# Final output rows of two latent blocks by early store plus DMA accumulate, with a reordered kernel tail and one load semaphore per input block

A Trainium2 kernel in raw Bass, reviewed for correctness before it was run.

## The reference

~~~python
import math
import jax, jax.numpy as jnp
from jax import lax
import numpy as np
D_MODEL = 1024
BATCH = 1
SEQ = 128
DEPTH = 1
DEC_BATCH = 1
DEC_SEQ = 512
PAST_LEN = 128
GRID_W = 64
N_HEADS = 4
D_QK = 64
D_V = 128
ATTN_W = N_HEADS * D_V
CONV_W = D_MODEL - ATTN_W
CONV_K = 3
IN_W = 3 * ATTN_W + 3 * CONV_W
N_GROUPS = 4
EXP_PER_GROUP = 4
N_EXPERTS = N_GROUPS * EXP_PER_GROUP
TOP_K = 2
D_EXPERT = 512
ROPE_BASE = 10000.0
Q_BLOCK = 128
EPS = 1e-6
kernel_name = "hymba_diffattn_shortconv_hiermoe_dit_step"
def rmsnorm(x, g):
    xf = x.astype(jnp.float32)
    y = xf * lax.rsqrt(jnp.mean(xf * xf, axis=-1, keepdims=True) + EPS)
    return (y * g.astype(jnp.float32)).astype(x.dtype)
def adaln(cond, w_mod, b_mod):
    m = jnp.einsum('nd,de->ne', jax.nn.silu(cond), w_mod) + b_mod
    return jnp.split(m[:, None, :], 6, axis=-1)
def axial_rope_tables(L):
    n_rows = L // GRID_W
    row = jnp.repeat(jnp.arange(n_rows), GRID_W).astype(jnp.float32)
    col = jnp.tile(jnp.arange(GRID_W), n_rows).astype(jnp.float32)
    nf = D_QK // 4
    inv = ROPE_BASE ** (-jnp.arange(nf, dtype=jnp.float32) / nf)
    ar = row[:, None] * inv
    ac = col[:, None] * inv
    ang = jnp.concatenate([ar, ar, ac, ac], axis=-1)
    return jnp.cos(ang), jnp.sin(ang)
def apply_axial_rope(x, cos, sin):
    x4 = x.reshape(x.shape[:-1] + (2, 2, D_QK // 4))
    rot = jnp.stack([-x4[..., 1, :], x4[..., 0, :]], axis=-2).reshape(x.shape)
    c = cos[:, None, :]
    s = sin[:, None, :]
    return (x.astype(jnp.float32) * c + rot.astype(jnp.float32) * s).astype(x.dtype)
def diff_attention(q, k, v, lam):
    B, H, Lq, _ = q.shape
    nb = Lq // Q_BLOCK
    scale = 1.0 / math.sqrt(D_QK)
    qb = q.reshape(B, H, nb, Q_BLOCK, 2 * D_QK).transpose(2, 0, 1, 3, 4)
    k1, k2 = k[..., :D_QK], k[..., D_QK:]
    def block(qi):
        s1 = jnp.einsum('bhqd,bhkd->bhqk', qi[..., :D_QK], k1).astype(jnp.float32) * scale
        s2 = jnp.einsum('bhqd,bhkd->bhqk', qi[..., D_QK:], k2).astype(jnp.float32) * scale
        p = jax.nn.softmax(s1, axis=-1) - lam * jax.nn.softmax(s2, axis=-1)
        return jnp.einsum('bhqk,bhkd->bhqd', p.astype(v.dtype), v)
    o = lax.map(block, qb)
    return o.transpose(1, 2, 0, 3, 4).reshape(B, H, Lq, D_V)
def short_conv(u, w):
    return lax.conv_general_dilated(
        u, w[:, None, :].astype(u.dtype), window_strides=(1,), padding=((1, 1),),
        dimension_numbers=('NWC', 'WIO', 'NWC'), feature_group_count=u.shape[-1])
def token_mixer(h, p, lam, lam_init, rope, ctx_kv):
    B, L, _ = h.shape
    z = jnp.einsum('bld,de->ble', h, p['w_in'])
    q, k, v, gb, gc, u = jnp.split(
        z, [ATTN_W, 2 * ATTN_W, 3 * ATTN_W, 3 * ATTN_W + CONV_W, 3 * ATTN_W + 2 * CONV_W], axis=-1)
    q = q.reshape(B, L, N_HEADS, 2, D_QK).transpose(0, 2, 1, 3, 4)
    k = k.reshape(B, L, N_HEADS, 2, D_QK).transpose(0, 2, 1, 3, 4)
    v = v.reshape(B, L, N_HEADS, D_V).transpose(0, 2, 1, 3)
    if rope is not None:
        q = apply_axial_rope(q, rope[0], rope[1])
        k = apply_axial_rope(k, rope[0], rope[1])
    q = q.reshape(B, N_HEADS, L, 2 * D_QK)
    k = k.reshape(B, N_HEADS, L, 2 * D_QK)
    if ctx_kv is not None:
        k_all = jnp.concatenate([ctx_kv[0].astype(k.dtype), k], axis=2)
        v_all = jnp.concatenate([ctx_kv[1].astype(v.dtype), v], axis=2)
    else:
        k_all, v_all = k, v
    o = diff_attention(q, k_all, v_all, lam)
    o = rmsnorm(o, p['subln_g']) * (1.0 - lam_init)
    o = o.transpose(0, 2, 1, 3).reshape(B, L, ATTN_W)
    y_conv = gb * short_conv(gc * u, p['conv_w'])
    out = jnp.einsum('ble,ed->bld', jnp.concatenate([o, y_conv], axis=-1), p['w_o'])
    return out, k, v
def hier_moe(h, p):
    B, L, D = h.shape
    t = h.reshape(B * L, D)
    pg = jax.nn.softmax(jnp.einsum('td,dg->tg', t, p['w_rg']).astype(jnp.float32), axis=-1)
    g_sel = jnp.argmax(pg, axis=-1)
    p_sel = jnp.max(pg, axis=-1, keepdims=True)
    le = jnp.einsum('td,de->te', t, p['w_re']).astype(jnp.float32).reshape(-1, N_GROUPS, EXP_PER_GROUP)
    le_sel = jnp.einsum('tg,tge->te', jax.nn.one_hot(g_sel, N_GROUPS, dtype=jnp.float32), le)
    wt, idx = lax.top_k(jax.nn.softmax(le_sel, axis=-1), TOP_K)
    wt = wt / jnp.sum(wt, axis=-1, keepdims=True) * p_sel
    eidx = g_sel[:, None] * EXP_PER_GROUP + idx
    gate = jnp.sum(jax.nn.one_hot(eidx, N_EXPERTS, dtype=jnp.float32) * wt[..., None], axis=1)
    y = jnp.zeros((B * L, D), jnp.float32)
    for e in range(N_EXPERTS):
        a = jax.nn.silu(t @ p['w_eg'][e]) * (t @ p['w_eu'][e])
        y = y + gate[:, e:e + 1] * (a @ p['w_ed'][e]).astype(jnp.float32)
    return y.astype(h.dtype).reshape(B, L, D)
def layer(x, mod, p, lam, lam_init, rope, ctx_kv):
    shift1, scale1, gate1, shift2, scale2, gate2 = mod
    h = rmsnorm(x, p['g_pre1']) * (1 + scale1) + shift1
    out, k, v = token_mixer(h, p, lam, lam_init, rope, ctx_kv)
    x = x + gate1 * rmsnorm(out, p['g_post1'])
    h = rmsnorm(x, p['g_pre2']) * (1 + scale2) + shift2
    x = x + gate2 * rmsnorm(hier_moe(h, p), p['g_post2'])
    return x, k, v
def setup_inputs(seed: int = 0) -> dict:
    key = jax.random.key(seed)
    ks = jax.random.split(key, 26)
    def nrm(k, shape, s):
        return jax.random.normal(k, shape, jnp.float32) * s
    D = D_MODEL
    return {
        "x_prompt": nrm(ks[0], (BATCH, SEQ, D), 1.0),
        "x_sample": nrm(ks[1], (DEC_BATCH, DEC_SEQ, D), 1.0),
        "cache_k": nrm(ks[2], (DEC_BATCH, DEPTH, N_HEADS, PAST_LEN, 2 * D_QK), 1.0),
        "cache_v": nrm(ks[3], (DEC_BATCH, DEPTH, N_HEADS, PAST_LEN, D_V), 1.0),
        "c": nrm(ks[4], (DEC_BATCH, D), 1.0),
        "c_ctx": nrm(ks[5], (D,), 1.0),
        "w_mod": nrm(ks[6], (DEPTH, D, 6 * D), 0.5 * D ** -0.5),
        "b_mod": nrm(ks[7], (DEPTH, 6 * D), 0.02),
        "g_pre1": 1.0 + nrm(ks[8], (DEPTH, D), 0.02),
        "g_post1": 1.0 + nrm(ks[9], (DEPTH, D), 0.02),
        "g_pre2": 1.0 + nrm(ks[10], (DEPTH, D), 0.02),
        "g_post2": 1.0 + nrm(ks[11], (DEPTH, D), 0.02),
        "w_in": nrm(ks[12], (DEPTH, D, IN_W), D ** -0.5),
        "conv_w": nrm(ks[13], (DEPTH, CONV_K, CONV_W), CONV_K ** -0.5),
        "lambda_q1": nrm(ks[14], (DEPTH, D_QK), 0.1),
        "lambda_k1": nrm(ks[15], (DEPTH, D_QK), 0.1),
        "lambda_q2": nrm(ks[16], (DEPTH, D_QK), 0.1),
        "lambda_k2": nrm(ks[17], (DEPTH, D_QK), 0.1),
        "subln_g": 1.0 + nrm(ks[18], (DEPTH, D_V), 0.02),
        "w_o": nrm(ks[19], (DEPTH, D, D), D ** -0.5),
        "w_router_group": nrm(ks[20], (DEPTH, D, N_GROUPS), D ** -0.5),
        "w_router_expert": nrm(ks[21], (DEPTH, D, N_EXPERTS), D ** -0.5),
        "w_exp_gate": nrm(ks[22], (DEPTH, N_EXPERTS, D, D_EXPERT), D ** -0.5),
        "w_exp_up": nrm(ks[23], (DEPTH, N_EXPERTS, D, D_EXPERT), D ** -0.5),
        "w_exp_down": nrm(ks[24], (DEPTH, N_EXPERTS, D_EXPERT, D), D_EXPERT ** -0.5),
    }
def reference(x_prompt, x_sample, cache_k, cache_v, c, c_ctx, w_mod, b_mod,
              g_pre1, g_post1, g_pre2, g_post2, w_in, conv_w,
              lambda_q1, lambda_k1, lambda_q2, lambda_k2, subln_g, w_o,
              w_router_group, w_router_expert, w_exp_gate, w_exp_up, w_exp_down):
    rope = axial_rope_tables(x_sample.shape[1])
    xp = x_prompt
    xs = x_sample
    new_k = []
    new_v = []
    for l in range(DEPTH):
        lam_init = 0.8 - 0.6 * math.exp(-0.3 * l)
        lam = (jnp.exp(jnp.sum(lambda_q1[l].astype(jnp.float32) * lambda_k1[l].astype(jnp.float32)))
               - jnp.exp(jnp.sum(lambda_q2[l].astype(jnp.float32) * lambda_k2[l].astype(jnp.float32)))
               + lam_init)
        p = {
            'w_in': w_in[l], 'w_o': w_o[l], 'conv_w': conv_w[l], 'subln_g': subln_g[l],
            'g_pre1': g_pre1[l], 'g_post1': g_post1[l], 'g_pre2': g_pre2[l], 'g_post2': g_post2[l],
            'w_rg': w_router_group[l], 'w_re': w_router_expert[l],
            'w_eg': w_exp_gate[l], 'w_eu': w_exp_up[l], 'w_ed': w_exp_down[l],
        }
        mod_ctx = adaln(c_ctx[None, :], w_mod[l], b_mod[l])
        mod_lat = adaln(c, w_mod[l], b_mod[l])
        xp, kp, vp = layer(xp, mod_ctx, p, lam, lam_init, None, None)
        new_k.append(kp)
        new_v.append(vp)
        xs, _, _ = layer(xs, mod_lat, p, lam, lam_init, rope, (cache_k[:, l], cache_v[:, l]))
    new_cache_k = jnp.stack(new_k, axis=1)
    new_cache_v = jnp.stack(new_v, axis=1)
    return (xp, xs, new_cache_k, new_cache_v)
_drawn_inputs = setup_inputs
def setup_inputs(seed=0):
    import zlib
    import numpy as np
    out = dict(_drawn_inputs(seed))
    spreads = {}
    factors = {'g_post2': 23.811, 'lambda_q1': 10.934}
    for name, (base, spread) in spreads.items():
        noise = np.random.default_rng([zlib.crc32(name.encode()), seed]).standard_normal(out[name].shape)
        drawn = base * np.exp(spread * noise) if base else spread * noise
        out[name] = __import__('jax').numpy.asarray(drawn.astype(out[name].dtype))
    for name, factor in factors.items():
        out[name] = (out[name] * factor).astype(out[name].dtype)
    return out
~~~

## The kernel before

This version passed the check below.

Parts that the change does not touch are left out, as marked.

~~~python
import itertools
import math
from contextlib import ExitStack
import concourse.bass as bass
from concourse import mybir
F32 = mybir.dt.float32
F32R = mybir.dt.float32r
I32 = mybir.dt.int32
U32 = mybir.dt.uint32
ALU = mybir.AluOpType
ACT = mybir.ActivationFunctionType
AX = mybir.AxisListType.X
P = 128
D = 1024
KC = D // P
L_LAT, L_CTX, L_PAST = 512, 128, 128
TB = (L_LAT + L_CTX) // P
CTX = TB - 1
TOK = TB * P
H, DV, DQ = 4, 128, 64
KEYS = L_PAST + L_LAT
N = 512
NEXP, GROUPS, EPG, FE = 16, 4, 4, 512
EPS = 1e-6
SCALE = 1.0 / math.sqrt(DQ)
LAM_INIT = 0.8 - 0.6 * math.exp(-0.3 * 0)
BIG = 1e30
N_MOD, N_IN, N_O = 6 * D // N, 3, 2
MOD_EARLY = 4
RAW, SPLIT = 4, 8
QUARTER = 2 * N
MAX_TILES = NEXP + (2 * TOK - 1) // P
MAX_PAIRS = (MAX_TILES + 1) // 2
XS_TILES = 2 * MAX_PAIRS + 1
MOE_RAW = 12
EARLY = (0, 2, 1, 3)
BLOCKS = (3, CTX, 0, 1, 2)
LOW, HIGH = 3 * P, 2 * P
EDGE = L_LAT + 2
def build(nc, a):
# ... lines 41 to 46 left out
    mod_d = nc.dram_tensor("mod_rows", [2, 6 * D], F32).ap()
    xs_d = nc.dram_tensor("expert_rows", [XS_TILES * P, D], F32).ap()
    os_d = xs_d
    ctx = ExitStack()
    with ctx:
        def sb(name, shape, dt=F32):
            return ctx.enter_context(nc.sbuf_tensor(name, shape, dt))
        def sem(name):
            return ctx.enter_context(nc.semaphore(name))
# ... lines 56 to 72 left out
        ps = ctx.enter_context(nc.psum_tensor("ps", [P, 8, N], F32))
# ... lines 74 to 83 left out
        V = qkv[:, 5632:5632 + 6 * N].rearrange("p (b n) -> p b n", b=6)
        def col(i, n=1):
            return small[:, i:i + n]
        gpre1 = col(16, 8)
        convw = col(24, 12).rearrange("p (t c) -> p t c", t=3)
        subg = col(36)
        lamq = col(37, 2)
        A1 = col(40, 16).rearrange("p (c k) -> p c k", c=2)
        B1 = col(56, 16).rearrange("p (c k) -> p c k", c=2)
        ssq, rt, rstd = col(84, 5), col(89, 5), col(94, 5)
        lamp = col(99)
        nlam = col(100)
        epsc = col(101)
        lamw = col(102, 4)
        gate = col(106, 10).rearrange("p (j b) -> p j b", j=2)
        nm = col(116, 4).rearrange("p (u c) -> p u c", c=2)
        r2, tco = col(120, 2), col(122, 2)
        em, vv, fr = col(124, 4), col(128, 4), col(132, 4)
        rto = col(136, 4)
        ss2, rt2, rs2 = col(140, 5), col(145, 5), col(150, 5)
        ss3, rt3, rs3 = col(155, 5), col(160, 5), col(165, 5)
        ss4, rt4, rs4 = col(170, 5), col(175, 5), col(186, 5)
        sm = col(192, 40).rearrange("p (u c) -> p u c", c=2)
        oss = col(232, 20)
        logit = sb("logits", [P, TB, GROUPS + NEXP])
        rawl = [sem(f"raw_loaded{i}") for i in range(MOE_RAW)]
        early = [sem(f"early_loaded{i}") for i in range(8)]
        x_in = [sem(f"x_in{b}") for b in range(TB)]
        x_again = [sem(f"x_again{b}") for b in range(TB)]
        S = {n: sem(n) for n in ("yg1 last_oh last_tr last_ev dn_last last_rows y_mm cv_hi cv_lo "
            "stage_in cond_in vec_tr rope_in ck_in cv_in wr_in "
            "hi lo cond_rows cond_tr cond_cols sel_ready zero_pads bmod_in hf_lat hf_ctx cat_hi cat_lo xT_lo aT_lo consts rms1 xn_ready "
            "lam_prod lam_mm lam_cp lam_exp "
            "mod_q mod_ev mod_sum mod_row col_mm a1_ready modst0 modst1 modout0 modout1 h_tr h_trc hT_lat hT_ctx "
            "z_mm roped v_done qk_tr qkT conv_mm conv_c conv_u conv_y cache_out "
            "s_mm neg_max exp0 exp1 p_ready p_tr pt_act pv_mm o_evac o_var o_root o_norm o_tr o_cat "
            "gate1_in scale2_in shift2_in gate2_in "
            "wo_mm wo_ev x2s rt2s rt3s h2s h2_tr h2T_ev lg_mm "
            "count_in first_oh first_half oh_ready cum_mm slots steer_ready zero_src zeroed scattered "
            "xs_in0 xs_in1 xs_tr xT_act g_mm u_mm sil act_a a_tr aT_ev dn_mm o_act os_out0 os_out1 "
            "ysq yrt yout y_dma dve_chain act_chain pool_chain").split()}
        def quarters(kind, c, lo=0, hi=4):
            return [(kind, c, r) for r in range(lo, hi)]
        def half(h):
            return quarters("mod", MOD_EARLY + h // 2, 2 * (h % 2), 2 * (h % 2) + 2)
        HALVES = {3: (0, 1), 4: (2,), 5: (3, 4), 6: (5,), 7: (6, 7), 8: (8,), 9: (9, 10), 10: (11,),
                  11: (12, 13), 12: (14,), 13: (15,)}
        SUM_AT = {4: 4, 5: 5, 7: 6, 8: 7, 9: 8, 11: 9, 12: 10, 14: 11}
        SPLITS = {2: quarters("in", 1, 0, 1), 3: quarters("in", 1, 1, 3), 4: quarters("in", 1, 3, 4)}
# ... lines 133 to 135 left out
        STEP_SPLITS = {}
# ... lines 137 to 142 left out
        for g in range(2, 3 * TB):
            halves = HALVES.get(g, ())
            ring += half(halves[0]) if halves else []
            ring += SPLITS.get(g, [])
            ring += half(halves[1]) if len(halves) == 2 else []
        for u in range(13):
            ring += STEP_SPLITS[u]
        at_ring = {item: q for q, item in enumerate(ring)}
        split_order = ([("in", c) for c in range(N_IN)] + [("conv", c) for c in range(4)] + [("o", c) for c in range(N_O)])
        place = {item: n for n, item in enumerate(split_order)}
        PRE_Q = len(ring)
        PRE_S = 4 * len(split_order)
# ... lines 155 to 180 left out
        MODST = {}
# ... lines 182 to 185 left out
        UNITS = [(h, i) for i in range(TB) for h in range(H)]
        LAST = len(UNITS) - 1
        SC = (0, 1024)
        pt_ps = psf[:, 2048:2688]
        o_ps = ps[:, 5, 128:256]
        CONV_BANK = 6
        WO_BANK = (6, 6, 6, 0, 2)
# ... lines 193 to 196 left out
        def keys_of(u):
            return KEYS if BLOCKS[UNITS[u][1]] < CTX else L_CTX
        CONV = [(g, k) for g in range(12) for k in range(KC)]
        WO = [(i, j, k) for i in range(TB) for j in range(N_O) for k in range(0, KC, 2)]
        Cst = work[:, 0:TOK]
        CU = work[:, 656:656 + TOK + 4]
# ... lines 203 to 208 left out
        scale2, shift2 = raw[:, 0:2, :], raw[:, 2:4, :]
        gate2 = qkv[:, 4096:6144].rearrange("p (c d) -> p c d", c=2)
        h2T = [qkv[:, 6144:7168], qkv[:, 7168:8192]]
        def lin(tile, a, b):
# ... lines 213 to 235 left out
            return v if tile[0] is None else tile[0] * 32 + v
        xtile = [catT_mem[:, 0:1024], catT_mem[:, 1024:2048]]
        ostage = [catT_mem[:, 2048:3072], catT_mem[:, 3072:4096]]
        act_rows = qkv[:, 8192:8704]
        xS = hs[:, :, 0:1024].rearrange("p c (k t) -> p c k t", k=KC)
        aS = hs[:, :, 1024:1536].rearrange("p c (k t) -> p c k t", k=4)
        sil = work[:, 640:1152]
        last_oh = work[:, 1408:2048].rearrange("p (b s) -> p b s", b=TB)
        last_g = work[:, 1408:2048]
        last_u = small[:, 0:10]
        early_idx = sb("early_slots", [P, 2, TB], U32)
        LAST_BANKS = (0, 2, 6, 4, 0)
        ZERO_ROW = 2 * MAX_PAIRS * P
        oneh = work[:, 0:640].rearrange("p (b s) -> p b s", b=TB)
        count = condz[:, :, :].rearrange("p k c -> p (k c)")[:, 0:P]
        gathered = [sem(f"gathered{b}") for b in range(TB)]
        def qr(g):
            return work[:, 1024 + 512 * (g % 2):1536 + 512 * (g % 2)]
        rw = {}
        at = [0]
        def rwork(name, n):
            rw[name] = work[:, 1024 + at[0]:1024 + at[0] + n]
            at[0] += n
        for name, n in (("gm", 5), ("eq", 20), ("oh", 20), ("dg", 20), ("eg", 20), ("sg", 5), ("ps", 5), ("E", 80),
                        ("o1", 80), ("o2", 80), ("m1", 5), ("m2", 5), ("d2", 5), ("e2", 5), ("t80", 80), ("f", 5),
                        ("A", 96), ("R", 80), ("nt", 16), ("st", 16), ("b2", 16), ("r", 5), ("bA", 5), ("bB", 5),
                        ("tt", 16), ("cmp", 160), ("tile", 16), ("v", 5), ("np", 1), ("e1", 1), ("sl", 10), ("in", 10), ("io8", 16), ("e128", 16), ("c15", 16)):
            rwork(name, n)
        assert at[0] <= 1024
        ymem = ([raw[:, n, :] for n in range(RAW)] + [qkv[:, 2048:3072], qkv[:, 3072:4096]]
                + [catT_mem[:, n * D:(n + 1) * D] for n in (0, 1, 2, 4)])
        last_out = ostage[1]
        def yg(b, j):
            return ymem[2 * b + j]
        block = ctx.enter_context(nc.Block())
        @block.sync
        def _(sp):
            for b in range(TB):
                src = a["x_sample"][0, b * P:(b + 1) * P, :] if b < CTX else a["x_prompt"][0, :, :]
                sp.dma_start(x[:, b, :], src).then_inc(x_in[b], 16)
            def early_panel(n):
                c = EARLY[n]
                for r in range(4):
                    j = 4 * n + r
                    if j >= 8:
# ... lines 281 to 289 left out
            def ring_in(q):
# ... lines 291 to 299 left out
                else:
                    src = {"mod": w_mod, "in": w_in, "o": w_o}[kind]
                    sp.dma_start(raw[:, q % RAW, :].rearrange("p (k n) -> p k n", k=2),
                                 src[:, k:k + 2, c * N:(c + 1) * N]).then_inc(rawl[q % RAW], 16)
            early_panel(0)
            early_panel(1)
            for q in range(RAW):
                ring_in(q)
            early_panel(2)
            early_panel(3)
            for q in range(RAW, PRE_Q):
                ring_in(q)
            def x_back(b):
                src = a["x_sample"][0, b * P:(b + 1) * P, :] if b < CTX else a["x_prompt"][0, :, :]
                sp.dma_start(x[:, b, :], src).then_inc(x_again[b], 16)
            def row_in(out, v, c, done):
                sp.dma_start(out[:, c, :], mod_d[c:c + 1, v * D:(v + 1) * D].broadcast_to([P, D])).then_inc(done, 16)
            sp.wait_ge(S["modout0"], 16 * (N_MOD - MOD_EARLY) // 2)
            sp.wait_ge(S["modout1"], 16 * (N_MOD - MOD_EARLY) // 2)
            x_back(3)
            x_back(CTX)
            sp.wait_ge(S["conv_y"], 8)
            sp.wait_ge(S["zeroed"], 32 * XS_TILES)
            for c in range(2):
                row_in(gate1, 2, c, S["gate1_in"])
            sp.wait_ge(S["lo"], PRE_S)
            for c in range(2):
# ... lines 327 to 331 left out
            for b in range(3):
                x_back(b)
            def expert_quarters(tile, j, src, e):
                for r in range(4):
                    out = moe_raw(tile, j, r)
# ... lines 337 to 345 left out
                    rows = slice(2 * r, 2 * r + 2)
                    if src is w_ed:
                        rows = slice(r, r + 1)
                    else:
                        out = out.rearrange("p (k n) -> p k n", k=2)
                    sp.dma_start(out, src[e, :, rows, :].rearrange("a p k n -> p (a k) n")
                                 ).then_inc(moe_sem(tile, j, r), 16)
            def rows_in(tile):
                p = tile[1] % 2
                sp.wait_ge(S["xs_tr"], lin(tile, 1, -1))
                at = lin(tile, P, 0)
                src = xs_d[at:at + P, :] if tile[0] is None else xs_d[bass.ds(at, P), :]
                sp.dma_start(xtile[p], src).then_inc(S[f"xs_in{p}"], 16)
            def expert_of(tile):
                if tile[0] is None:
# ... lines 361 to 375 left out
            sp.dma_start(xtile[1], xs_d[P:2 * P, :]).then_inc(S["xs_in1"], 16)
            sp.dma_start(xtile[0], xs_d[2 * P:3 * P, :]).then_inc(S["xs_in0"], 16)
            expert_quarters((None, 1), 2, w_ed, slice(0, 1))
            sp.wait_ge(S["steer_ready"], 1)
            later = sp.value_load(steer[0:1, 30:31], min_val=NEXP // 2 - 1, max_val=MAX_PAIRS - 1)
            with sp.Fori(0, later) as i:
                tile_in((i, 2))
                tile_in((i, 3))
            expert_quarters((later, 2), 0, w_ed, expert_of((later, 1)))
            sp.wait_ge(S["lo"], moe_lo((later, 1), 1, 3))
            for c in range(2):
                row_in(gate2, 5, c, S["gate2_in"])
            for b in range(TB):
                sp.wait_ge(S["yout"], b + 1)
                dst = a["out_lat"][0, b * P:(b + 1) * P, :] if b < CTX else a["out_ctx"][0, :, :]
                sp.dma_start(dst, yg(b, 1)).then_inc(S["y_dma"], 16)
        @block.gpsimd
        def _(pool):
            pool.memset(ident[:, :], 0.0).then_inc(S["pool_chain"], 1)
            pool.memset(tri[:, :], 1.0).then_inc(S["pool_chain"], 1)
            pool.memset(bias_early, 0.0).then_inc(S["zero_pads"], 1)
            pool.memset(condz[:, :, :], 0.0).then_inc(S["zero_pads"], 1)
            pool.memset(ones[:, :], 1.0).then_inc(S["consts"], 1)
            pool.memset(epsc, EPS).then_inc(S["consts"], 1)
            pool.memset(col(181), 0.0).then_inc(S["os_out0"], 16)
            pool.memset(col(182), 0.0).then_inc(S["os_out1"], 16)
            pool.wait_ge(S["pool_chain"], 2)
            pool.affine_select(out=ident[:, :], in_=ident[:, :], compare_op=ALU.not_equal, fill=1.0, base=0,
# ... lines 404 to 450 left out
            pool.wait_ge(S["xs_tr"], lin((rest, 2), 1, 1))
            pool.wait_ge(S["lo"], moe_lo((rest, 1), 2, 3))
            pool.wait_ge(S["os_out0"], 16 * pairs + 16)
            pool.wait_ge(S["os_out1"], 16 * pairs)
            pool.wait_ge(S["last_oh"], 1)
            pool.tensor_tensor(col(180), epsc, epsc, ALU.add).then_inc(S["pool_chain"], 1)
            pool.wait_ge(S["pool_chain"], 3)
            for b in range(TB):
                for j in range(2):
                    pool.indirect_dma_start(out=yg(b, j), out_offset=None, in_=os_d[:, :],
                                            in_offset=bass.IndirectOffsetOnAxis(ap=early_idx[:, j, b:b + 1], axis=0)
                                            ).then_inc(gathered[b], 16)
        @block.scalar
        def _(act):
            n_chain = [0]
            def link(ins):
                n_chain[0] += 1
                ins.then_inc(S["act_chain"], 1)
                act.wait_ge(S["act_chain"], n_chain[0])
            act.dma_start(crow[0:KC, :], a["c"].rearrange("b (k p) -> (b k) p", p=P)).then_inc(S["cond_in"], 16)
            act.dma_start(crow[KC:2 * KC, :], a["c_ctx"].rearrange("(k p) -> k p", p=P)).then_inc(S["cond_in"], 16)
            act.dma_start(vrow[0:8, :], a["g_pre1"].rearrange("l (k p) -> (l k) p", p=P)).then_inc(S["stage_in"], 16)
            act.dma_start(vrow[8:20, :], a["conv_w"].rearrange("l t (c p) -> (l t c) p", p=P)).then_inc(S["stage_in"], 16)
            act.dma_start(vrow[20:21, :], a["subln_g"]).then_inc(S["stage_in"], 16)
            for r, pair in enumerate((("lambda_q1", "lambda_q2"), ("lambda_k1", "lambda_k2"))):
                for s, name in enumerate(pair):
                    act.dma_start(vrow[21 + r:22 + r, s * DQ:(s + 1) * DQ], a[name]).then_inc(S["stage_in"], 16)
            act.wait_ge(S["zero_pads"], 1)
# ... lines 479 to 481 left out
            act.wait_ge(S["consts"], 5)
            nc.scalar.activation(col(184), epsc, ACT.Sqrt)
            def split_hi(item):
                kind, c, r = item
# ... lines 486 to 496 left out
            for b in range(TB):
                act.wait_ge(x_in[b], 16)
                link(nc.scalar.activation(junk, x[:, b, :], ACT.Square, accum_out=ssq[:, b:b + 1]))
            nc.scalar.activation(rt, ssq, ACT.Sqrt, bias=epsc, scale=1.0 / D).then_inc(S["rms1"], 1)
            def hf_rows(k):
                return work[:, TOK * (k % 2):TOK * (k % 2 + 1)]
# ... lines 503 to 588 left out
            def o_root(i):
                act.wait_ge(S["o_var"], i + 1)
                nc.scalar.activation(rto, vv, ACT.Sqrt).then_inc(S["o_root"], 1)
            def heads_out(i):
                act.wait_ge(S["o_tr"], i + 1)
# ... lines 594 to 609 left out
            def conv_hi(i):
                act.wait_ge(S["conv_y"], 8)
                b = BLOCKS[i]
                nc.scalar.copy(hs[:, 0, b * D + N:(b + 1) * D], h2[:, b, N:D]).then_inc(S["cv_hi"], 1)
            def mixer_square(i):
                b = BLOCKS[i]
                banks = WO_BANK[i] * N
                act.wait_ge(S["wo_mm"], i + 1)
                link(nc.scalar.activation(h2[:, b, :], psf[:, banks:banks + D], ACT.Square, accum_out=ss2[:, b:b + 1]))
                if i < 2:
                    nc.scalar.copy(h2[:, b, :], psf[:, banks:banks + D]).then_inc(S["wo_ev"], 1)
            def mixer_root(i):
                b = BLOCKS[i]
                nc.scalar.activation(rt2[:, b:b + 1], ss2[:, b:b + 1], ACT.Sqrt, bias=epsc, scale=1.0 / D).then_inc(S["rt2s"], 1)
            def x2_square(i):
                b = BLOCKS[i]
                act.wait_ge(S["x2s"], i + 1)
                link(nc.scalar.activation(h2[:, b, :], x[:, b, :], ACT.Square, accum_out=ss3[:, b:b + 1]))
                nc.scalar.activation(rt3[:, b:b + 1], ss3[:, b:b + 1], ACT.Sqrt, bias=epsc, scale=1.0 / D).then_inc(S["rt3s"], 1)
            def h2T_out(i):
                act.wait_ge(S["h2_tr"], i + 1)
                if i >= 2:
                    act.wait_ge(S["lg_mm"], i - 1)
                nc.scalar.copy(h2T[i % 2], psf[:, 3072:4096]).then_inc(S["h2T_ev"], 1)
            exps(0)
            for u in range(LAST + 1):
                if u < 12 and u % 3 == 0:
                    conv_out(u)
                if u == 14:
                    mixer_square(0)
# ... lines 640 to 715 left out
            def out_rows(tile):
# ... lines 717 to 722 left out
                at = lin(tile, P, 0)
                dst = os_d[at:at + P, :] if i is None else os_d[bass.ds(at, P), :]
                act.dma_start(dst, ostage[p]).then_inc(S[f"os_out{p}"], 16)
            def gate_act(tile):
                act.wait_ge(S["g_mm"], lin(tile, 4, 4))
# ... lines 728 to 745 left out
            xT_hi((None, 1))
            act.wait_ge(S["last_tr"], 1)
            nc.scalar.copy(last_g[:, 0:N], ps[:, 5, :])
            nc.scalar.copy(last_g[:, N:TB * P], ps[:, 6, 0:P]).then_inc(S["last_ev"], 1)
            expert_tile((None, 1))
            later = act.value_load(steer[0:1, 30:31], min_val=NEXP // 2 - 1, max_val=MAX_PAIRS - 1)
            with act.Fori(0, later) as i:
                expert_tile((i, 2))
                expert_tile((i, 3))
            split_expert((later, 2), 0)
            aT_hi((later, 1))
            out_rows((later, 0))
            def gated_row(b):
                act.wait_ge(gathered[b], 32)
                nc.scalar.activation(yg(b, 1), yg(b, 1), ACT.Identity, scale=gate[:, 1, b:b + 1]).then_inc(S["yg1"], 1)
            def row_square(b):
                y = psf[:, LAST_BANKS[b] * N:LAST_BANKS[b] * N + D]
                act.wait_ge(S["y_mm"], b + 1)
                link(nc.scalar.activation(yg(b, 1), y, ACT.Square, accum_out=ss4[:, b:b + 1]))
                nc.scalar.activation(rt4[:, b:b + 1], ss4[:, b:b + 1], ACT.Sqrt, bias=epsc, scale=1.0 / D).then_inc(S["yrt"], 1)
            for b in range(TB):
                gated_row(b)
                if b >= 2:
                    row_square(b - 2)
            row_square(TB - 2)
            row_square(TB - 1)
            act.wait_ge(S["y_dma"], 16 * TB)
            act.wait_ge(S["cache_out"], 32)
        @block.vector
        def _(dve):
            n_chain = [0]
            def link(ins):
                n_chain[0] += 1
                ins.then_inc(S["dve_chain"], 1)
                dve.wait_ge(S["dve_chain"], n_chain[0])
            tt, ts, stt = nc.vector.tensor_tensor, nc.vector.tensor_scalar, nc.vector.scalar_tensor_tensor
            dve.wait_ge(S["consts"], 5)
            nc.vector.reduce_sum(sel[:, :], ident[:, :].rearrange("p (j m) -> p m j", j=4)[:, 0:2, :], axis=AX).then_inc(S["sel_ready"], 1)
            dve.wait_ge(S["cond_tr"], 1)
# ... lines 785 to 808 left out
            def mod_columns(f):
# ... lines 810 to 813 left out
                nc.vector.tensor_copy(B1[:, :, ks], sh)
                stt(A1[:, 0, ks], sc[:, 0, :], 1.0, gpre1[:, ks], ALU.add, ALU.mult)
                link(stt(A1[:, 1, ks], sc[:, 1, :], 1.0, gpre1[:, ks], ALU.add, ALU.mult))
                ts(col(183), epsc, 1.0, None, ALU.mult).then_inc(S["a1_ready"], 1)
            def hf_rows(k):
                return work[:, TOK * (k % 2):TOK * (k % 2 + 1)]
# ... lines 820 to 860 left out
            def rope_rows(g):
# ... lines 862 to 866 left out
                if b == CTX:
                    nc.vector.tensor_copy(qr(g), src).then_inc(S["roped"], 1)
                    return
                if g >= 1:
# ... lines 871 to 874 left out
                sin = rope[:, b, 1, :].rearrange("p (a s d) -> p a s d", a=2, s=2)
                tt(t1.rearrange("p (g d) -> p g d", g=8), src.rearrange("p (g d) -> p g d", g=8), cos, ALU.mult).then_inc(S["dve_chain"], 1)
                n_chain[0] += 1
                sv = src.rearrange("p (g a s d) -> p g a s d", g=8, a=2, s=2)
# ... lines 879 to 887 left out
            def mod_row(c):
# ... lines 889 to 891 left out
                if c >= MOD_EARLY + 2:
                    dve.wait_ge(S[f"modout{c % 2}"], 16 * ((c - MOD_EARLY) // 2))
                src = ps[0:2, mod_bank(c), :]
                if c in norm_of:
                    link(tt(row, src, brow, ALU.add))
                    one = 1.0 if c in (8, 9) else 0.0
                    stt(row, row, one, grow, ALU.add, ALU.mult).then_inc(S["mod_row"], 1)
                else:
                    tt(row, src, brow, ALU.add).then_inc(S["mod_row"], 1)
            dve.wait_ge(S["rope_in"], 32)
            for g in range(3, 3 * TB):
# ... lines 903 to 926 left out
            def combine(u):
# ... lines 928 to 931 left out
                link(nc.vector.reciprocal(r, sm[:, u, 1:2]))
                link(stt(t, sm[:, u, 0:1], nlam, r, ALU.mult, ALU.mult))
                stt(p, e2_mem[:, 0:nk], t, p, ALU.mult, ALU.add).then_inc(S["p_ready"], 1)
            def conv_gate(cb):
                dve.wait_ge(S["conv_mm"], 3 * cb + 2)
# ... lines 937 to 940 left out
            def conv_taps(cb):
                dve.wait_ge(S["conv_u"], 2 * cb + 2)
                n = TOK + 2
                link(ts(taps, CU[:, 0:n], convw[:, 0, cb:cb + 1], None, ALU.mult))
                link(stt(taps, CU[:, 1:n + 1], convw[:, 1, cb:cb + 1], taps, ALU.mult, ALU.add))
                link(stt(taps, CU[:, 2:n + 2], convw[:, 2, cb:cb + 1], taps, ALU.mult, ALU.add))
            def conv_out(cb):
                dve.wait_ge(S["conv_mm"], 3 * cb + 3)
# ... lines 949 to 952 left out
            def block_var(i):
                dve.wait_ge(S["o_evac"], H * (i + 1))
                s1 = sm[:, H * i:H * (i + 1), 0]
                link(stt(em, s1, EPS, s1, ALU.mult, ALU.mult))
                stt(vv, oss[:, H * i:H * (i + 1)], 1.0 / DV, em, ALU.mult, ALU.add).then_inc(S["o_var"], 1)
            def block_norm(i):
                dve.wait_ge(S["o_root"], i + 1)
# ... lines 960 to 964 left out
                tt(hs[:, 1, b * D:b * D + N], h2[:, b, 0:N], hs[:, 0, b * D:b * D + N].bitcast(F32), ALU.subtract).then_inc(S["cat_lo"], 1)
            def conv_lo(i):
                b = BLOCKS[i]
                dve.wait_ge(S["cv_hi"], i + 1)
                tt(hs[:, 1, b * D + N:(b + 1) * D], h2[:, b, N:D], hs[:, 0, b * D + N:(b + 1) * D].bitcast(F32),
                   ALU.subtract).then_inc(S["cv_lo"], 1)
            def mixer_add(i):
                b = BLOCKS[i]
                c = 1 if b == CTX else 0
                banks = WO_BANK[i] * N
                rows = h2[:, b, :] if i < 2 else psf[:, banks:banks + D]
                dve.wait_ge(S["gate1_in"], 32)
                dve.wait_ge(x_again[b], 16)
                dve.wait_ge(S["rt2s"], i + 1)
                link(nc.vector.reciprocal(rs2[:, b:b + 1], rt2[:, b:b + 1]))
                link(stt(h2[:, b, :], rows, rs2[:, b:b + 1], gate1[:, c, :], ALU.mult, ALU.mult))
                tt(x[:, b, :], x[:, b, :], h2[:, b, :], ALU.add).then_inc(S["x2s"], 1)
            def second_norm(i):
                b = BLOCKS[i]
                c = 1 if b == CTX else 0
                dve.wait_ge(S["scale2_in"], 32)
                dve.wait_ge(S["shift2_in"], 32)
                dve.wait_ge(S["rt3s"], i + 1)
                link(nc.vector.reciprocal(rs3[:, b:b + 1], rt3[:, b:b + 1]))
                link(stt(h2[:, b, :], x[:, b, :], rs3[:, b:b + 1], scale2[:, c, :], ALU.mult, ALU.mult))
                tt(h2[:, b, :], h2[:, b, :], shift2[:, c, :], ALU.add).then_inc(S["h2s"], 1)
            maxes(0)
# ... lines 992 to 1062 left out
            link(tt(v3("dg"), G, bcast(rw["gm"], GROUPS), ALU.subtract))
            link(stt(v3("oh"), v3("dg"), 0.0, ranked(GROUPS), ALU.is_equal, ALU.mult))
            link(nc.vector.reduce_max(rw["f"], v3("oh"), axis=AX))
            link(tt(v3("oh"), v3("oh"), bcast(rw["f"], GROUPS), ALU.is_equal))
# ... lines 1067 to 1074 left out
            tt(rw["d2"], rw["m2"], rw["m1"], ALU.subtract).then_inc(S["oh_ready"], 1)
            dve.wait_ge(S["exp0"], len(UNITS) + 2)
            link(nc.vector.reduce_sum(rw["sg"], v3("eg"), axis=AX))
            link(nc.vector.reciprocal(rw["ps"], rw["sg"]))
# ... lines 1079 to 1091 left out
            for j in range(2, 5):
                link(stt(rw["nt"], cntp, float(P * j), rw["nt"], ALU.is_gt, ALU.add))
            link(nc.vector.tensor_tensor_scan(rw["st"], ones[:, 0:16], rw["nt"], 0.0, ALU.mult, ALU.add))
            link(tt(rw["b2"], rw["st"], rw["nt"], ALU.subtract))
            link(stt(rw["b2"], rw["b2"], float(P), rw["c15"], ALU.mult, ALU.add))
            every = lambda name: rw[name].rearrange("p (o n) -> p o n", o=1).broadcast_to([P, TB, 16])
            rw["slot"] = rw["E"]
            link(tt(v3("slot"), v3("R"), every("e128"), ALU.add))
            link(stt(v3("t80"), v3("R"), float(P), every("b2"), ALU.is_ge, ALU.mult))
            link(tt(v3("slot"), v3("slot"), v3("t80"), ALU.add))
            dve.wait_ge(S["h2s"], TB)
            for j, o in enumerate(("o1", "o2")):
                link(tt(v3("t80"), v3(o), v3("slot"), ALU.mult))
                slot = rw["sl"][:, j * TB:(j + 1) * TB]
# ... lines 1106 to 1151 left out
            for b in range(TB):
                link(ts(last_oh[:, b, :], count, last_u[:, TB + b:TB + b + 1], rw["e2"][:, b:b + 1], ALU.is_equal, ALU.mult))
                link(stt(last_oh[:, b, :], count, last_u[:, b:b + 1], last_oh[:, b, :], ALU.is_equal, ALU.add))
                ins = ts(last_oh[:, b, :], last_oh[:, b, :], gate[:, 0, b:b + 1], None, ALU.mult)
            ins.then_inc(S["last_oh"], 1)
            xT_lo((None, 0), (1,))
            split_lo_moe((None, 0), 1)
# ... lines 1159 to 1170 left out
            dve.wait_ge(S["os_out1"], 16 * later_out)
            def row_sum(b):
                dve.wait_ge(S["yg1"], b + 1)
                stt(yg(b, 0), yg(b, 0), gate[:, 0, b:b + 1], yg(b, 1), ALU.mult, ALU.add).then_inc(S["ysq"], 1)
            def last_half(h):
                dve.wait_ge(S["dn_last"], h + 1)
                nc.vector.tensor_copy(last_out[:, h * N:(h + 1) * N], ps[:, 5 + h, :]).then_inc(S["last_rows"], 1)
            def row_out(b):
                c = 1 if b == CTX else 0
                y = psf[:, LAST_BANKS[b] * N:LAST_BANKS[b] * N + D]
                dve.wait_ge(S["yrt"], b + 1)
                link(nc.vector.reciprocal(rs4[:, b:b + 1], rt4[:, b:b + 1]))
                link(stt(yg(b, 0), y, rs4[:, b:b + 1], gate2[:, c, :], ALU.mult, ALU.mult))
                tt(yg(b, 1), yg(b, 0), x[:, b, :], ALU.add).then_inc(S["yout"], 1)
            last_half(0)
            last_half(1)
            row_sum(0)
            row_sum(1)
            for b in range(TB):
                if b + 2 < TB:
                    row_sum(b + 2)
                row_out(b)
        @block.tensor
        def _(pe):
            mm = nc.tensor.matmul
            def part_ready(n, k):
                if k % 2 == 0:
                    pe.wait_ge(S["lo"], 4 * n + k // 2 + 1)
            PASSES = ((0, 0), (0, 1), (1, 0))
            def mod_early(n):
                if n >= 2:
                    pe.wait_ge(S["a1_ready"], 1)
                for k in range(KC):
                    if n == 1 and k == 4:
# ... lines 1205 to 1239 left out
            def ctx_transposes(f):
# ... lines 1241 to 1244 left out
                for j in range(4):
                    k = 4 * f + j
                    ins = nc.tensor.transpose(ps[:, 2, j * P:(j + 1) * P], x[:, CTX, k * P:(k + 1) * P], ident[:, :])
                ins.then_inc(S["h_trc"], 1)
            def h_transposes(k):
# ... lines 1250 to 1254 left out
            def z_first(k):
                n = place["in", 0]
                pe.wait_ge(S["hT_ctx"], k + 1)
                part_ready(n, k)
                for g, bank in enumerate((3, 6, 7)):
                    for s, m in PASSES:
                        ins = mm(ps[:, bank, :], hS[:, s, k, g * P:(g + 1) * P], weight(n, k, m),
# ... lines 1262 to 1363 left out
            def wo_chunk(i, j, k):
                b, banks = BLOCKS[i], WO_BANK[i]
                if j == 0 and k == KC // 2:
                    pe.wait_ge(S["cv_lo"], i + 1)
                if j == 0 and k == 0:
                    pe.wait_ge(S["cat_lo"], i + 1)
# ... lines 1370 to 1526 left out
            def last_transposes():
                pe.wait_ge(S["last_oh"], 1)
                for b in range(TB):
                    ins = nc.tensor.transpose(ps[:, 5 + b // 4, (b % 4) * P:(b % 4 + 1) * P], last_oh[:, b, :], ident[:, :])
                ins.then_inc(S["last_tr"], 1)
            def last_down(tile, turn):
                pe.wait_ge(S["aT_lo"], lin(tile, 1, 1))
                pe.wait_ge(S["o_act"], lin(tile, 1, 0))
                for half in range(2):
                    for k in range(4):
                        pe.wait_ge(S["lo"], moe_lo(turn, 0, k))
                        for s, m in PASSES:
                            ins = mm(ps[:, 5 + half, :], aS[:, s, k, :], spl[:, moe_split_slot(turn, 0, k), m, half * N:(half + 1) * N],
                                     start=(k == 0 and s + m == 0), stop=(k == 3 and s == 1))
                    ins.then_inc(S["dn_last"], 1)
            def last_add(b, half):
                bank = LAST_BANKS[b] + half
                mm(ps[:, bank, :], last_g[:, b * P:(b + 1) * P], last_out[:, half * N:(half + 1) * N], start=True, stop=False)
            def row_add(b):
                pe.wait_ge(S["ysq"], b + 1)
                for half in range(2):
                    ins = mm(ps[:, LAST_BANKS[b] + half, :], ident[:, :], yg(b, 0)[:, half * N:(half + 1) * N], start=False, stop=True)
                ins.then_inc(S["y_mm"], 1)
            def expert_tile(tile):
                gate_up(tile)
                x_transposes((tile[0], tile[1] + 1))
                if tile[0] is None:
                    pe.wait_ge(S["last_ev"], 1)
                down((tile[0], tile[1] - 1), tile, 2)
                a_transposes(tile)
# ... lines 1557 to 1577 left out
            last_down((later, 1), (later, 2))
            pe.wait_ge(S["xT_lo"], lin((later, 2), 2, 2))
            pe.wait_ge(S["last_rows"], 1)
            last_add(0, 0)
            last_add(1, 0)
            pe.wait_ge(S["last_rows"], 2)
            last_add(0, 1)
            row_add(0)
            last_add(1, 1)
            row_add(1)
            for b in range(2, TB):
                if b == TB - 1:
                    pe.wait_ge(S["yout"], 1)
                last_add(b, 0)
                last_add(b, 1)
                row_add(b)
_INS = ["x_prompt", "x_sample", "cache_k", "cache_v", "c", "c_ctx", "w_mod", "b_mod", "g_pre1", "g_post1", "g_pre2",
        "g_post2", "w_in", "conv_w", "lambda_q1", "lambda_k1", "lambda_q2", "lambda_k2", "subln_g", "w_o",
        "w_router_group", "w_router_expert", "w_exp_gate", "w_exp_up", "w_exp_down"]
_OUTS = [("out_ctx", (1, 128, 1024)), ("out_lat", (1, 512, 1024)),
         ("out_k", (1, 1, 4, 128, 128)), ("out_v", (1, 1, 4, 128, 128))]
def rope_tables():
    import numpy as np
    t = np.arange(L_LAT)
    inv = (np.float32(10000.0) ** (-np.arange(16, dtype=np.float32) / np.float32(16))).astype(np.float32)
# ... lines 1603 to 1607 left out
def kernel(**inputs):
# ... lines 1609 to 1613 left out
    for name in _INS:
        v = np.ascontiguousarray(inputs[name])
        arrays[f"in_{name}"] = v
        aps[name] = nc.dram_tensor(f"in_{name}", v.shape, mybir.dt.from_np(v.dtype), kind="ExternalInput").ap()
    arrays["rope"] = rope_tables()
    aps["rope"] = nc.dram_tensor("rope", arrays["rope"].shape, F32, kind="ExternalInput").ap()
    for name, shape in _OUTS:
        aps[name] = nc.dram_tensor(name, shape, F32, kind="ExternalOutput").ap()
# ... lines 1622 to 1625 left out
~~~

## The change

The tail is shortened by taking the last residual add of blocks 0 and 1 off VectorE. The residual rows of these blocks go to the output as soon as the mixer has produced them, and a GpSimd DMA later accumulates the normalised, gated expert rows onto them. VectorE and ScalarE interleave their tail steps so that each block's square and output start earlier, and a dummy `Sqrt` warms the activation table. The second load of each x block reuses `x_in[b]` with a count of 32, which frees five semaphores.

~~~diff
--- before.py
+++ after.py
@@ -108,10 +108,9 @@
         logit = sb("logits", [P, TB, GROUPS + NEXP])
         rawl = [sem(f"raw_loaded{i}") for i in range(MOE_RAW)]
         early = [sem(f"early_loaded{i}") for i in range(8)]
         x_in = [sem(f"x_in{b}") for b in range(TB)]
-        x_again = [sem(f"x_again{b}") for b in range(TB)]
-        S = {n: sem(n) for n in ("yg1 last_oh last_tr last_ev dn_last last_rows y_mm cv_hi cv_lo "
+        S = {n: sem(n) for n in ("yg1 yscaled x_out y_added last_oh last_tr last_ev dn_last last_rows y_mm cv_hi cv_lo "
             "stage_in cond_in vec_tr rope_in ck_in cv_in wr_in "
             "hi lo cond_rows cond_tr cond_cols sel_ready zero_pads bmod_in hf_lat hf_ctx cat_hi cat_lo xT_lo aT_lo consts rms1 xn_ready "
             "lam_prod lam_mm lam_cp lam_exp "
             "mod_q mod_ev mod_sum mod_row col_mm a1_ready modst0 modst1 modout0 modout1 h_tr h_trc hT_lat hT_ctx "
@@ -244,8 +243,9 @@
         last_g = work[:, 1408:2048]
         last_u = small[:, 0:10]
         early_idx = sb("early_slots", [P, 2, TB], U32)
         LAST_BANKS = (0, 2, 6, 4, 0)
+        ADDED = (0, 1)
         ZERO_ROW = 2 * MAX_PAIRS * P
         oneh = work[:, 0:640].rearrange("p (b s) -> p b s", b=TB)
         count = condz[:, :, :].rearrange("p k c -> p (k c)")[:, 0:P]
         gathered = [sem(f"gathered{b}") for b in range(TB)]
@@ -264,8 +264,10 @@
         assert at[0] <= 1024
         ymem = ([raw[:, n, :] for n in range(RAW)] + [qkv[:, 2048:3072], qkv[:, 3072:4096]]
                 + [catT_mem[:, n * D:(n + 1) * D] for n in (0, 1, 2, 4)])
         last_out = ostage[1]
+        def out_block(b):
+            return a["out_lat"][0, b * P:(b + 1) * P, :] if b < CTX else a["out_ctx"][0, :, :]
         def yg(b, j):
             return ymem[2 * b + j]
         block = ctx.enter_context(nc.Block())
         @block.sync
@@ -310,9 +312,9 @@
             for q in range(RAW, PRE_Q):
                 ring_in(q)
             def x_back(b):
                 src = a["x_sample"][0, b * P:(b + 1) * P, :] if b < CTX else a["x_prompt"][0, :, :]
-                sp.dma_start(x[:, b, :], src).then_inc(x_again[b], 16)
+                sp.dma_start(x[:, b, :], src).then_inc(x_in[b], 16)
             def row_in(out, v, c, done):
                 sp.dma_start(out[:, c, :], mod_d[c:c + 1, v * D:(v + 1) * D].broadcast_to([P, D])).then_inc(done, 16)
             sp.wait_ge(S["modout0"], 16 * (N_MOD - MOD_EARLY) // 2)
             sp.wait_ge(S["modout1"], 16 * (N_MOD - MOD_EARLY) // 2)
@@ -384,12 +386,11 @@
             expert_quarters((later, 2), 0, w_ed, expert_of((later, 1)))
             sp.wait_ge(S["lo"], moe_lo((later, 1), 1, 3))
             for c in range(2):
                 row_in(gate2, 5, c, S["gate2_in"])
-            for b in range(TB):
-                sp.wait_ge(S["yout"], b + 1)
-                dst = a["out_lat"][0, b * P:(b + 1) * P, :] if b < CTX else a["out_ctx"][0, :, :]
-                sp.dma_start(dst, yg(b, 1)).then_inc(S["y_dma"], 16)
+            for n, b in enumerate(range(len(ADDED), TB)):
+                sp.wait_ge(S["yout"], n + 1)
+                sp.dma_start(out_block(b), yg(b, 1)).then_inc(S["y_dma"], 16)
         @block.gpsimd
         def _(pool):
             pool.memset(ident[:, :], 0.0).then_inc(S["pool_chain"], 1)
             pool.memset(tri[:, :], 1.0).then_inc(S["pool_chain"], 1)
@@ -459,8 +460,12 @@
                 for j in range(2):
                     pool.indirect_dma_start(out=yg(b, j), out_offset=None, in_=os_d[:, :],
                                             in_offset=bass.IndirectOffsetOnAxis(ap=early_idx[:, j, b:b + 1], axis=0)
                                             ).then_inc(gathered[b], 16)
+            pool.wait_ge(S["x_out"], 16 * len(ADDED))
+            for b in ADDED:
+                pool.wait_ge(S["yscaled"], b + 1)
+                pool.dma_start(out_block(b), yg(b, 1), accum_op=ALU.add).then_inc(S["y_added"], 16)
         @block.scalar
         def _(act):
             n_chain = [0]
             def link(ins):
@@ -623,8 +628,10 @@
                 nc.scalar.activation(rt2[:, b:b + 1], ss2[:, b:b + 1], ACT.Sqrt, bias=epsc, scale=1.0 / D).then_inc(S["rt2s"], 1)
             def x2_square(i):
                 b = BLOCKS[i]
                 act.wait_ge(S["x2s"], i + 1)
+                if b in ADDED:
+                    act.dma_start(out_block(b), x[:, b, :]).then_inc(S["x_out"], 16)
                 link(nc.scalar.activation(h2[:, b, :], x[:, b, :], ACT.Square, accum_out=ss3[:, b:b + 1]))
                 nc.scalar.activation(rt3[:, b:b + 1], ss3[:, b:b + 1], ACT.Sqrt, bias=epsc, scale=1.0 / D).then_inc(S["rt3s"], 1)
             def h2T_out(i):
                 act.wait_ge(S["h2_tr"], i + 1)
@@ -762,15 +769,16 @@
                 y = psf[:, LAST_BANKS[b] * N:LAST_BANKS[b] * N + D]
                 act.wait_ge(S["y_mm"], b + 1)
                 link(nc.scalar.activation(yg(b, 1), y, ACT.Square, accum_out=ss4[:, b:b + 1]))
                 nc.scalar.activation(rt4[:, b:b + 1], ss4[:, b:b + 1], ACT.Sqrt, bias=epsc, scale=1.0 / D).then_inc(S["yrt"], 1)
-            for b in range(TB):
+            nc.scalar.activation(col(184), epsc, ACT.Sqrt)
+            gated_row(0)
+            for b in range(1, TB):
                 gated_row(b)
-                if b >= 2:
-                    row_square(b - 2)
-            row_square(TB - 2)
+                row_square(b - 1)
             row_square(TB - 1)
-            act.wait_ge(S["y_dma"], 16 * TB)
+            act.wait_ge(S["y_added"], 16 * len(ADDED))
+            act.wait_ge(S["y_dma"], 16 * (TB - len(ADDED)))
             act.wait_ge(S["cache_out"], 32)
         @block.vector
         def _(dve):
             n_chain = [0]
@@ -973,9 +981,9 @@
                 c = 1 if b == CTX else 0
                 banks = WO_BANK[i] * N
                 rows = h2[:, b, :] if i < 2 else psf[:, banks:banks + D]
                 dve.wait_ge(S["gate1_in"], 32)
-                dve.wait_ge(x_again[b], 16)
+                dve.wait_ge(x_in[b], 32)
                 dve.wait_ge(S["rt2s"], i + 1)
                 link(nc.vector.reciprocal(rs2[:, b:b + 1], rt2[:, b:b + 1]))
                 link(stt(h2[:, b, :], rows, rs2[:, b:b + 1], gate1[:, c, :], ALU.mult, ALU.mult))
                 tt(x[:, b, :], x[:, b, :], h2[:, b, :], ALU.add).then_inc(S["x2s"], 1)
@@ -1179,18 +1187,21 @@
                 c = 1 if b == CTX else 0
                 y = psf[:, LAST_BANKS[b] * N:LAST_BANKS[b] * N + D]
                 dve.wait_ge(S["yrt"], b + 1)
                 link(nc.vector.reciprocal(rs4[:, b:b + 1], rt4[:, b:b + 1]))
+                if b in ADDED:
+                    stt(yg(b, 1), y, rs4[:, b:b + 1], gate2[:, c, :], ALU.mult, ALU.mult).then_inc(S["yscaled"], 1)
+                    return
                 link(stt(yg(b, 0), y, rs4[:, b:b + 1], gate2[:, c, :], ALU.mult, ALU.mult))
                 tt(yg(b, 1), yg(b, 0), x[:, b, :], ALU.add).then_inc(S["yout"], 1)
             last_half(0)
             last_half(1)
             row_sum(0)
             row_sum(1)
             for b in range(TB):
+                row_out(b)
                 if b + 2 < TB:
                     row_sum(b + 2)
-                row_out(b)
         @block.tensor
         def _(pe):
             mm = nc.tensor.matmul
             def part_ready(n, k):
@@ -1586,9 +1597,9 @@
             last_add(1, 1)
             row_add(1)
             for b in range(2, TB):
                 if b == TB - 1:
-                    pe.wait_ge(S["yout"], 1)
+                    pe.wait_ge(S["yscaled"], 1)
                 last_add(b, 0)
                 last_add(b, 1)
                 row_add(b)
 _INS = ["x_prompt", "x_sample", "cache_k", "cache_v", "c", "c_ctx", "w_mod", "b_mod", "g_pre1", "g_post1", "g_pre2",
~~~

## The check

The check is the build for the chip, then a run in the instruction-level simulator with its race detector on. The run must end, and the outputs must be finite and agree with the reference within bounds. The ways it can end:

A. it passes
B. a data race: two accesses to the same memory (SBUF, PSUM or DRAM) that nothing orders, a PSUM bank conflict among them
C. a semaphore race: a wait that different increments can meet, or an increment or clear that is not ordered with a wait and can change what the wait sees
D. deadlock or hang: instructions wait on each other for ever, whether the build finds the cycle, the simulator stops, or the run times out
E. NaN or inf turns up in an output or on the way
F. wrong values: finite, but they differ from the reference by more than the check allows
G. a read of memory that was never written or still holds another tile's data, or an access out of bounds
H. the build refuses the kernel: no space, an operand or instruction that the hardware rules do not allow, or a check of the builder such as low-precision accumulation
I. the chip stops the program with an error

## The review, before the run

**Output DRAM, blocks 0 and 1 (highest risk).** There are two writers. ScalarE issues `act.dma_start(out_block(b), x[:, b, :])` and GpSimd issues the accumulating `pool.dma_start(..., accum_op=ALU.add)`.
- The accumulate reads its destination, so the store must have landed. `pool.wait_ge(S["x_out"], 16 * len(ADDED))` waits for 32, the full total of both stores, so no partial count can pass.
- The two accumulates target different rows.
- SP now starts at `range(len(ADDED), TB)`, so it never touches these blocks.
- The Trainium skill (DMA: Bandwidth & Descriptors) restricts accumulation to the GpSimd queue, which is the one used. Both sides are fp32, 128 rows of 1024.

**Source of the early store.** `BLOCKS` puts blocks 0 and 1 at i = 2 and 3. The wait `x2s >= i+1` follows the add that writes `x[:, b, :]`. After that x is only read, as in the old version, which used it at the very end.

**`yg(b, 1)` for b in ADDED.**
- ScalarE's Square writes it as scratch. That instruction is linked before the `Sqrt` that raises `yrt`.
- VectorE waits for `yrt` before its `stt` overwrites it.
- `yscaled` is attached to that `stt`, and the pool waits for 1 and then 2, in VectorE's order.
- Nothing writes raw[1] or raw[3] afterwards.

**PSUM banks 0 and 1, reused by block 4.** PE waits for `yscaled >= 1`. That increment comes from VectorE's read of block 0's rows, and ScalarE's read precedes it through `yrt`. Blocks 2 and 3 use banks 6,7 and 4,5 after `last_rows >= 2`, as before.

**Deadlock in the new order.**
- ScalarE: gated 0, gated 1, square 0, gated 2, square 1, gated 3, square 2, gated 4, square 3, square 4.
- VectorE: sum 0, sum 1, out 0, sum 2, out 1, sum 3, out 2, sum 4, out 3, out 4.
- PE: add 0 to add 3, then the `yscaled` wait, then add 4.
- Square b needs add b, which needs sum b, which needs gated b. Out b needs square b.
- Sum 2 follows out 0, which needs only square 0, and gated 2 comes right after square 0. The same pattern holds for 3 and 4.
- Add 4 needs out 0, which does not depend on add 4. There is no cycle.

**Counts.**
- `yout` rises three times; SP waits for 1, 2, 3.
- `y_dma` totals 48, and ScalarE waits for `16 * (TB - len(ADDED))` = 48.
- `y_added` totals 32 and is waited at 32. `yrt`, `ysq` and `y_mm` still reach 5.

**`x_in[b]` with two loads.**
- The first wait is for 16. A second load issued too early could meet it.
- ScalarE's Square reads `x[:, b, :]` after that wait. `x_back(b)` overwrites the same bytes, and the version that passed already ordered that overwrite after the read.
- So the wait for 16 is over before the second set of increments starts.
- `dve.wait_ge(x_in[b], 32)` needs both loads complete.
- The semaphore total falls by two: three added, five removed.

**Same-engine hazards.**
- `reciprocal` is linked before the `stt` that uses `rs4`.
- The ADDED branch returns without a dependent VectorE instruction.
- Block 2's `yg(2, 0)` is rewritten only after PE's read, through `y_mm` and `yrt`.
- The dummy `Sqrt` writes `col(184)`, outside `rt4` (175–179) and `rs4` (186–190). The earlier write there is on the same engine, with many links between.

**Numerics.** The product y·rs4·gate2 and the sum with x are the same fp32 operations. Only the place of the add changes.

**Unseen code.** `row_out` shows no wait on `gate2_in`. The accepted version must order that load in the omitted VectorE lines, and `row_out(0)` still comes after them. A leftover use of `x_again` would fail at build, but the writer and reader that are shown were both converted.

**Least trust.** The accumulating DMA onto an output tensor is the only new kind of instruction here. It depends on the builder and simulator accepting it and on the `x_out` wait. That wait has the full count.

A 0.90, B 0.03, C 0.02, D 0.01, E 0.005, F 0.01, G 0.005, H 0.015, I 0.005

Forecast: A.

## The result

The version passed the check.

## An earlier try

An earlier version of this change failed with a semaphore race:

~~~text
SemaphoreRace: SP (I-607) increments semaphore 242:y_dma from 32 to 48 and is not ordered after Pool (I-5757)'s wait for it >= 32, which can be met by Pool (I-830) (incremented it to 16), Pool (I-832) (incremented it to 32) and also by Pool (I-832) (incremented it to 32) and this update: on hardware the wait may pass after either.
~~~

From that version to this one:

~~~diff
--- before.py
+++ after.py
@@ -103,19 +103,19 @@
         ss2, rt2, rs2 = col(140, 5), col(145, 5), col(150, 5)
         ss3, rt3, rs3 = col(155, 5), col(160, 5), col(165, 5)
         ss4, rt4, rs4 = col(170, 5), col(175, 5), col(186, 5)
         sm = col(192, 40).rearrange("p (u c) -> p u c", c=2)
         oss = col(232, 20)
         logit = sb("logits", [P, TB, GROUPS + NEXP])
         rawl = [sem(f"raw_loaded{i}") for i in range(MOE_RAW)]
         early = [sem(f"early_loaded{i}") for i in range(8)]
         x_in = [sem(f"x_in{b}") for b in range(TB)]
-        S = {n: sem(n) for n in ("yg1 yscaled x_out last_oh last_tr last_ev dn_last last_rows y_mm cv_hi cv_lo "
+        S = {n: sem(n) for n in ("yg1 yscaled x_out y_added last_oh last_tr last_ev dn_last last_rows y_mm cv_hi cv_lo "
             "stage_in cond_in vec_tr rope_in ck_in cv_in wr_in "
             "hi lo cond_rows cond_tr cond_cols sel_ready zero_pads bmod_in hf_lat hf_ctx cat_hi cat_lo xT_lo aT_lo consts rms1 xn_ready "
             "lam_prod lam_mm lam_cp lam_exp "
             "mod_q mod_ev mod_sum mod_row col_mm a1_ready modst0 modst1 modout0 modout1 h_tr h_trc hT_lat hT_ctx "
             "z_mm roped v_done qk_tr qkT conv_mm conv_c conv_u conv_y cache_out "
             "s_mm neg_max exp0 exp1 p_ready p_tr pt_act pv_mm o_evac o_var o_root o_norm o_tr o_cat "
             "gate1_in scale2_in shift2_in gate2_in "
             "wo_mm wo_ev x2s rt2s rt3s h2s h2_tr h2T_ev lg_mm "
             "count_in first_oh first_half oh_ready cum_mm slots steer_ready zero_src zeroed scattered "
@@ -458,19 +458,19 @@
             pool.wait_ge(S["pool_chain"], 3)
             for b in range(TB):
                 for j in range(2):
                     pool.indirect_dma_start(out=yg(b, j), out_offset=None, in_=os_d[:, :],
                                             in_offset=bass.IndirectOffsetOnAxis(ap=early_idx[:, j, b:b + 1], axis=0)
                                             ).then_inc(gathered[b], 16)
             pool.wait_ge(S["x_out"], 16 * len(ADDED))
             for b in ADDED:
                 pool.wait_ge(S["yscaled"], b + 1)
-                pool.dma_start(out_block(b), yg(b, 1), accum_op=ALU.add).then_inc(S["y_dma"], 16)
+                pool.dma_start(out_block(b), yg(b, 1), accum_op=ALU.add).then_inc(S["y_added"], 16)
         @block.scalar
         def _(act):
             n_chain = [0]
             def link(ins):
                 n_chain[0] += 1
                 ins.then_inc(S["act_chain"], 1)
                 act.wait_ge(S["act_chain"], n_chain[0])
             act.dma_start(crow[0:KC, :], a["c"].rearrange("b (k p) -> (b k) p", p=P)).then_inc(S["cond_in"], 16)
             act.dma_start(crow[KC:2 * KC, :], a["c_ctx"].rearrange("(k p) -> k p", p=P)).then_inc(S["cond_in"], 16)
@@ -770,19 +770,20 @@
                 act.wait_ge(S["y_mm"], b + 1)
                 link(nc.scalar.activation(yg(b, 1), y, ACT.Square, accum_out=ss4[:, b:b + 1]))
                 nc.scalar.activation(rt4[:, b:b + 1], ss4[:, b:b + 1], ACT.Sqrt, bias=epsc, scale=1.0 / D).then_inc(S["yrt"], 1)
             nc.scalar.activation(col(184), epsc, ACT.Sqrt)
             gated_row(0)
             for b in range(1, TB):
                 gated_row(b)
                 row_square(b - 1)
             row_square(TB - 1)
-            act.wait_ge(S["y_dma"], 16 * TB)
+            act.wait_ge(S["y_added"], 16 * len(ADDED))
+            act.wait_ge(S["y_dma"], 16 * (TB - len(ADDED)))
             act.wait_ge(S["cache_out"], 32)
         @block.vector
         def _(dve):
             n_chain = [0]
             def link(ins):
                 n_chain[0] += 1
                 ins.then_inc(S["dve_chain"], 1)
                 dve.wait_ge(S["dve_chain"], n_chain[0])
             tt, ts, stt = nc.vector.tensor_tensor, nc.vector.tensor_scalar, nc.vector.scalar_tensor_tensor
~~~

## Which parts matter

Each of these was run through the same check:

- the change without its part at lines 388 to 463 (from `for b in range(TB):`) of the kernel before: deadlocked ("DeadlockException: Deadlock detected! / simulate(): machine quiescent with 5 timeline(s) still parked — deadlock: /   core 0 I-1802: parked on SemWait { wait: SyncWait { sync_type: semaphore, id: 128, ant_name: Some("y_added"), wait_mode: sem_ge_imm, wait_value: Some(32), wait_reg: None }, receive_overhead_ns: 4 }")
- the change without its part at lines 627 to 772 (from `link(nc.scalar.activation(h2[:, b, :], x[:, b, :], ACT.Square, accum_o`) of the kernel before: deadlocked ("DeadlockException: Deadlock detected! / simulate(): machine quiescent with 5 timeline(s) still parked — deadlock: /   core 0 I-1799: parked on SemWait { wait: SyncWait { sync_type: semaphore, id: 243, ant_name: Some("y_dma"), wait_mode: sem_ge_imm, wait_value: Some(80), wait_reg: None }, receive_overhead_ns: 4 }")

## Why

**Output rows of blocks 0 and 1.** ScalarE stores the residual with `act.dma_start(out_block(b), x[:, b, :])`. GpSimd later reads and rewrites the same DRAM with `accum_op=ALU.add`. The order comes from `pool.wait_ge(S["x_out"], 16 * len(ADDED))`, that is 32, the sum of both stores. Because the wait asks for the full total, it does not matter which store adds its counts first. SP starts at `range(len(ADDED), TB)`, so it no longer writes these rows.

**One completion semaphore per issuing queue.** The earlier try decides this point. There the accumulates and SP's stores both raised `y_dma`, and the tool reported a Pool wait for `>= 32`. That wait could be met by the two Pool increments, or by one of them and SP's. Nothing ordered SP's store after that wait.

The cure moved the accumulates to `y_added`. Now only two Pool DMAs raise `y_added`, to 32, and three SP stores raise `y_dma`, to 48. ScalarE waits for each full total. The printed Pool code holds no wait on `y_dma`, so the evidence does not say where instruction I-5757 comes from.

**Counts that must change together.** `row_out` now raises `yout` only for blocks 2, 3 and 4, so it reaches 3. SP waits for `n + 1`, that is 1, 2 and 3.

- Without the SP and Pool part, the run deadlocked. ScalarE's wait for `y_added` 32 stands near the end of its stream, and the accumulates that would raise it were gone. By count, the old SP loop would also stop at `yout >= 4`, though the printed message names only `y_added`.
- Without the ScalarE part, the run deadlocked too. ScalarE's old wait asks `y_dma` for 80, and SP's three stores give 48. By count, Pool also waits for `x_out` 32, whose two stores were removed.

**Source rows of the accumulate.** ScalarE writes `yg(b, 1)` as scratch for its Square, which is linked before the `Sqrt` that raises `yrt`. VectorE waits for `yrt`, overwrites the rows, and attaches `yscaled` to that same `stt`. Pool waits for `yscaled` 1 and then 2, so each DMA reads finished rows.

**PSUM banks 0 and 1.** Block 4 uses the banks of block 0. PE's `pe.wait_ge(S["yscaled"], 1)` follows VectorE's last read of block 0's rows. ScalarE's read came before that, through `yrt`.

**New tail order.** ScalarE squares block b-1 after gating block b. VectorE puts out block b before summing block b+2. Square 0 needs add 0, sum 0 and gated 0, all of which come earlier on their engines. Add 4 needs out 0, which does not need add 4.

**`x_in[b]` used twice.** ScalarE waits for 16 before its first read, and `x_back` adds a second 16. The reload overwrites the bytes of that read, so an order that protects the bytes also puts the wait first. `dve.wait_ge(x_in[b], 32)` needs both loads. The pass agrees, but some of the ordering lines are left out.

**Not settled.** No run isolates the merged `x_in`, the dummy `Sqrt` or the tail reordering. Whether the kernel became faster is not shown.

## On a chip

The pass does not show timing, so it leaves open whether the accumulating DMAs at the end cost more than the saved VectorE adds. For correctness on a chip, the Trainium skill (DMA: Bandwidth & Descriptors) says an accumulate reads its destination and writes it later with nothing holding the bytes between, and that the earlier DMA's full semaphore count is the cure; the code waits for `x_out` 32.

## The review in hindsight

The forecast was right. The deciding steps were the full-total wait on `x_out`, the per-engine walk through the new tail, and the recount of `yout` to three; the two runs with a part left out bear on the counts.

The counts are right, but one check is thin. Under **Counts** the review wrote "`y_dma` totals 48" and "`y_added` totals 32", and stopped at totals. The same arithmetic would have accepted the earlier try, where five DMAs gave 80 and ScalarE waited for 80, yet the tool found a semaphore race. For these two semaphores, unlike `x_out` and `x_in[b]`, the review did not ask which queues raise them, or whether a mix of increments could meet a wait. The separate names `y_added` and `y_dma` answer that question, and the review passed over them. The Pool wait in the tool's message is not written out in the printed code.

## What to carry to other kernels

When a transfer moves from another DMA queue to the GpSimd queue, as the accumulates did here, give it its own completion semaphore. A matching total is not enough: list every issuer of increments and ask whether a different mix could meet any wait. Change the waits with the producers, since both runs with one side left out ended in a deadlock over a count that could no longer be reached. Before a DMA accumulates onto bytes that another DMA wrote, wait for that DMA's full count, and check that no other DMA's increments can meet the wait in its place.
